# A change to a kernel

A Trainium2 kernel in Tile. Each change is traced through the code before it is run; then its result is given, and at the end why.

## The inputs

From the reference program:

~~~python
D_MODEL = 1024
BATCH = 1
SEQ = 256
DEPTH = 1
HEAD_DIM = 64
BRANCH_HEADS = 6
BRANCH_WIDTH = BRANCH_HEADS * HEAD_DIM
N_BRANCH = 5
MOBA_BLOCK = 256
MOBA_TOPK = 3
MOBA_QCHUNK = 64
DILATED_GROUPS = ((128, 1), (512, 4), (2048, 16))
N_DIL_GROUPS = 3
BAND = 128
FOX_BLOCK = 128
GDN_CHUNK = 64
CONV_K = 4
MEM_LEN = 256
MEM_HEADS = 4
MEM_HEAD_DIM = BRANCH_WIDTH // MEM_HEADS
A_QKV = 3 * BRANCH_WIDTH
B_QK = 2 * N_DIL_GROUPS * BRANCH_WIDTH
B_V = BRANCH_WIDTH
C_QKV = 3 * BRANCH_WIDTH
C_F = BRANCH_HEADS
D_QKV = 3 * BRANCH_WIDTH
D_BETA = BRANCH_HEADS
D_DECAY = BRANCH_HEADS
E_Q = BRANCH_WIDTH
Z_W = N_BRANCH * BRANCH_WIDTH
MERGE_W = N_BRANCH * D_MODEL
IN_SPLIT_SIZES = (A_QKV, B_QK, B_V, C_QKV, C_F, D_QKV, D_BETA, D_DECAY, E_Q, Z_W, MERGE_W)
D_IN = A_QKV + B_QK + B_V + C_QKV + C_F + D_QKV + D_BETA + D_DECAY + E_Q + Z_W + MERGE_W
DEEPNORM_ALPHA = (2 * DEPTH) ** 0.25
DEEPNORM_BETA = (8 * DEPTH) ** -0.25
NEG = -1e30
LN_EPS = 1e-5
RMS_EPS = 1e-6
def setup_inputs(seed: int = 0) -> dict:
    key = jax.random.key(seed)
    ks = jax.random.split(key, 16)
    nrm = jax.random.normal
    x = nrm(ks[0], (BATCH, SEQ, D_MODEL), jnp.float32)
    mem = nrm(ks[1], (BATCH, MEM_LEN, D_MODEL), jnp.float32)
    mem_ln_g = 1.0 + 0.02 * nrm(ks[2], (D_MODEL,), jnp.float32)
    mem_ln_b = 0.02 * nrm(ks[3], (D_MODEL,), jnp.float32)
    w_in = nrm(ks[4], (DEPTH, D_MODEL, D_IN), jnp.float32) * D_MODEL ** -0.5
    b_in = 0.02 * nrm(ks[5], (DEPTH, D_IN), jnp.float32)
    conv_w = nrm(ks[6], (DEPTH, CONV_K, D_QKV), jnp.float32) * CONV_K ** -0.5
    a_log = jnp.log(jax.random.uniform(ks[7], (DEPTH, BRANCH_HEADS), jnp.float32, 1.0, 16.0))
    dt = jnp.exp(jax.random.uniform(ks[8], (DEPTH, BRANCH_HEADS), jnp.float32, np.log(1e-3), np.log(1e-1)))
    dt_bias = dt + jnp.log(-jnp.expm1(-dt))
    gdn_norm_w = 1.0 + 0.02 * nrm(ks[9], (DEPTH, HEAD_DIM), jnp.float32)
    w_mem_kv = nrm(ks[10], (DEPTH, D_MODEL, 2 * BRANCH_WIDTH), jnp.float32) * D_MODEL ** -0.5
    w_branch = nrm(ks[11], (DEPTH, N_BRANCH, BRANCH_WIDTH, D_MODEL), jnp.float32) * (BRANCH_WIDTH ** -0.5 * DEEPNORM_BETA)
    w_out = nrm(ks[12], (DEPTH, D_MODEL, D_MODEL), jnp.float32) * (D_MODEL ** -0.5 * DEEPNORM_BETA)
    ln_g = 1.0 + 0.02 * nrm(ks[13], (DEPTH, D_MODEL), jnp.float32)
    ln_b = 0.02 * nrm(ks[14], (DEPTH, D_MODEL), jnp.float32)
    return {'x': x, 'mem': mem, 'mem_ln_g': mem_ln_g, 'mem_ln_b': mem_ln_b, 'w_in': w_in, 'b_in': b_in, 'conv_w': conv_w, 'a_log': a_log, 'dt_bias': dt_bias, 'gdn_norm_w': gdn_norm_w, 'w_mem_kv': w_mem_kv, 'w_branch': w_branch, 'w_out': w_out, 'ln_g': ln_g, 'ln_b': ln_b}
def setup_inputs(seed=0):
    import zlib
    import numpy as np
    out = dict(_drawn_inputs(seed))
    spreads = {}
    factors = {'mem': 5.7,
     'mem_ln_g': 8.0,
     'mem_ln_b': 24.464,
     'b_in': 8.0,
     'a_log': 2.93,
     'gdn_norm_w': 64.0,
     'w_mem_kv': 5.579,
     'ln_g': 7.523,
     'ln_b': 7.871}
    for name, (base, spread) in spreads.items():
        noise = np.random.default_rng([zlib.crc32(name.encode()), seed]).standard_normal(out[name].shape)
        drawn = base * np.exp(spread * noise) if base else spread * noise
        out[name] = jnp.asarray(drawn.astype(out[name].dtype))
    for name, factor in factors.items():
        out[name] = (out[name] * factor).astype(out[name].dtype)
    return out
~~~

## The kernel

This version passes the check below. Parts that the changes do not touch are left out, as marked.

~~~python
from contextlib import ExitStack
import numpy as np
import concourse.bass as bass
import concourse.tile as tile
from concourse import mybir
from concourse._compat import with_exitstack
F32 = mybir.dt.float32
F32R = mybir.dt.float32r
AF = mybir.ActivationFunctionType
ALU = mybir.AluOpType
AX = mybir.AxisListType
P = 128
S = 256
D = 1024
KD = 8
BW = 384
H = 6
HD = 64
NB = 5
BIG = 1.0e30
ALPHA = 2.0 ** 0.25
LN_EPS = 1e-5
RMS_EPS = 1e-6
MAGIC = 1.5 * 2.0 ** 17
QSCALE = {"cq": -0.125, "aq": -0.125, "bq0": -0.125, "bq1": -0.125, "bq2": -0.125, "eq": 96.0 ** -0.5}
ORDER = ("dk dq cq dv ck zc av za ak zd aq bq0 bk0 bk2 bq1 merge_a bk1 bv"
         " merge_c zb bq2 ze eq mk mv merge_d merge_b merge_e").split()
MERGES = [n for n in ORDER if n.startswith("merge")]
STREAMS = "base c levels solve b a gate_d cross norm".split()
LIVES = 2, 2, 1, 2
SIDE, GAP, LD, SA, NRAW, NHI = 3, 1, 4, 1, 7, 3
CW, WARM, NPR, FINE, LATE = 6, 7, 7, 1, 4
FM = (["dq", "dk", "dv", "zc", "cq", "ck", "za", "aq", "ak", "zb"]
      + ["bq0", "bk0", "bq1", "bk1", "bq2", "bk2", "ze", "eq", "mk", "zd"])
TM = ["av", "bv", "mv"]
BR = {"a": 0, "b": 1, "c": 2, "d": 3, "e": 4}
C_ID, C_TRI, C_ONE, C_LO, C_MA, C_MG1, C_MG2, C_MG3 = (
    0, 128, 256, 384, 385, 769, 1153, 1537)
C_N = 1921
def _consts():
    i = np.arange(P)
    c = np.zeros((P, C_N), np.float32)
    c[:, C_ID:C_ID + P] = np.eye(P)
    c[:, C_TRI:C_TRI + P] = i[:, None] <= i[None, :]
    c[:, C_ONE:C_ONE + P] = 1.0
    def mask(ok):
        m = np.where(ok, 0.0, BIG)
        return np.concatenate([m[:P, :P], m[P:, :]], axis=1)
    t = np.arange(S)
    d = t[:, None] - t[None, :]
    c[:, C_MA:C_MA + 384] = mask(d >= 0)
    c[:, C_MG1:C_MG1 + 384] = mask((d >= 0) & (d <= 128))
    c[:, C_MG2:C_MG2 + 384] = mask((d >= 0) & (d % 4 == 0) & (d <= 512))
    c[:, C_MG3:C_MG3 + 384] = mask((d >= 0) & (d % 16 == 0) & (d <= 2048))
    c[:, C_LO] = -(i % 32 >= 16).astype(np.float32)
    return c
@with_exitstack
def kernel_body(ctx: ExitStack, tc: tile.TileContext, T: dict, out: bass.AP):
    nc = tc.nc
    cpool = ctx.enter_context(tc.tile_pool(name="cpool", bufs=1))
    wpool = ctx.enter_context(tc.tile_pool(name="wpool", bufs=3))
    f3 = ctx.enter_context(tc.tile_pool(name="f3", bufs=16))
    big = ctx.enter_context(tc.tile_pool(name="big", bufs=2))
    sp = ctx.enter_context(tc.tile_pool(name="sp", bufs=4))
    ps = ctx.enter_context(tc.tile_pool(name="ps", bufs=2, space=bass.MemoryType.PSUM))
    dr = ctx.enter_context(tc.tile_pool(name="dr", bufs=1, space=bass.MemoryType.DRAM))
    V_, A_, PE, G_ = nc.vector, nc.scalar, nc.tensor, nc.gpsimd
    uid = [0]
    def nm(s):
        uid[0] += 1
        return f"{s}_{uid[0]}"
    def bigt(shape, dt=F32):
        return big.tile(shape, dt, tag="big", name=nm("big"))
    def f3t(dt=F32, shape=(P, 3, S)):
        return f3.tile(list(shape), dt, tag="f3", name=nm("f3"))
    def spt(tag, shape, dt=F32, bufs=None):
        return sp.tile(list(shape), dt, tag=tag, name=nm(tag), bufs=bufs)
    def ct(name, shape, dt=F32):
        return cpool.tile(list(shape), dt, name=name)
    def pst(tag, shape, bufs):
        return ps.tile(list(shape), F32, tag=tag, name=nm(tag), bufs=bufs)
    def mmps(shape=(P, S)):
        return pst("mm", shape, 3)
    def lgps():
        return pst("lg", (P, 2, 512), 1)
    def tpps(shape):
        return pst("tp", shape, 2)
    def avps(shape):
        return pst("av", shape, 1)
    def split(hi, lo, src):
        A_.activation(hi, src, AF.Copy)
        V_.tensor_tensor(lo, src, hi.bitcast(F32), op=ALU.subtract)
    def mm3(pt, lh, ll, rh, rl, first, last, keep=False):
        for l, r, start, stop in ((lh, rh, first, False), (lh, rl, False, False), (ll, rh, False, last)):
            ins = PE.matmul(pt, l, r, start=start, stop=stop)
            if keep:
                tc.keep_in_program_order(ins)
    def together(*products):
        for pt, l, r, start, stop in products:
            PE.matmul(pt, l, r, start=start, stop=stop)
    HR = (slice(0, 64), slice(64, 128))
    xhi, xlo = ct("xhi", (P, KD, S), F32R), ct("xlo", (P, KD, S), F32R)
    cst = ct("cst", (P, C_N))
    vb, vcb = ct("vb", (P, 2, BW)), ct("vcb", (P, BW + 18))
    bcol = ct("bcol", (P, T["bcol"].shape[1]))
    cw, cwh = ct("cw", (P, 9, 4)), ct("cwh", (P, 9, 4))
    adt, gnw, mgb = ct("adt", (P, 12)), ct("gnw", (P, 1)), ct("mgb", (P, 2, KD))
    yacc = ct("yacc", (P, KD, S))
    sc, fg, ngt, beta = ct("sc", (P, 2, 18)), ct("fg", (P, 2, 18)), ct("ngt", (P, 2, 18)), ct("beta", (P, 2, 6))
    R = {}
    def K(o, n=P):
        return cst[:, o:o + n]
    ident = K(C_ID)
    def b_col(name, m):
        i = FM.index(name) * 3 + m
        return bcol[:, i:i + 1]
    units = []
    class Unit:
        def __init__(self, src, n, chunks, after=None, before=None, parts=1):
            self.src, self.n, self.chunks, self.after, self.before = src, n, chunks, after, before
            self.parts = [slice(i * n // parts, (i + 1) * n // parts) for i in range(parts)]
        def load(self):
            self.r = wpool.tile([P, 1024], F32, tag="raw", name=nm("raw"), bufs=NRAW)
            for i, p in enumerate(self.parts):
                if self.before is not None:
                    self.before[0](i, len(self.parts))
                nc.sync.dma_start(self.r[:, p], self.src[:, p])
        def split(self):
            self.h = wpool.tile([P, 1024], F32R, tag="hi", name=nm("hi"), bufs=NHI)
            self.l = wpool.tile([P, 1024], F32R, tag="lo", name=nm("lo"), bufs=NHI)
            for i, p in enumerate(self.parts):
                if self.before is not None:
                    self.before[1](i, len(self.parts))
                split(self.h[:, p], self.l[:, p], self.r[:, p])
    def need(name):
        while name is not None and name not in done:
            assert side
            tick[0] += 1
            stepper(side, SIDE)
    def fm_unit(src, evac, a=None):
        st = {}
        def chunk(u, k0, k1):
            if k0 == 0:
                need(a)
                st["p"] = mmps()
            ahi, alo = (xhi, xlo) if a is None else (R["mhi"], R["mlo"])
            h, l = (t[:, :u.n].rearrange("p (k c) -> p k c", k=KD) for t in (u.h, u.l))
            for k in range(k0, k1):
                mm3(st["p"], h[:, k], l[:, k], ahi[:, k], alo[:, k], k == 0, k == KD - 1)
        units.append(Unit(src, 1024, [lambda u: chunk(u, 0, 3), lambda u: chunk(u, 3, 6), lambda u: chunk(u, 6, 8)],
                          lambda: evac(st["p"])))
    def fm_block(name, evac, a=None):
        w = T["wf"][FM.index(name)]
        for m in range(3):
            fm_unit(w[:, m * 1024:(m + 1) * 1024], lambda p, m=m: evac(p, m, b_col(name, m)), a)
    def tm_block(w, n, evac, a=None, before=None):
        st = {}
        def chunk(u, i, kk):
            ahi, alo = (xhi, xlo) if a is None else (R["mhi"], R["mlo"])
            if i == 0 and kk == 0:
                st["p"] = [mmps((P, n)) for _ in range(2)]
            h, l = (t[:, :u.n].rearrange("p (k c) -> p k c", k=2) for t in (u.h, u.l))
            k = 2 * i + kk
            for t in range(2):
                ts = slice(t * P, (t + 1) * P)
                mm3(st["p"][t], ahi[:, k, ts], alo[:, k, ts], h[:, kk], l[:, kk], k == 0, k == KD - 1)
        def after():
            for t in range(2):
                evac(st["p"][t], t)
        for i in range(4):
            units.append(Unit(w[:, i * 2 * n:(i + 1) * 2 * n], 2 * n,
                              [lambda u, i=i: chunk(u, i, 0), lambda u, i=i: chunk(u, i, 1)],
                              after if i == 3 else None,
                              None if before is None else [lambda j, n, i=i, f=f: f(i, j, n) for f in before],
                              2 if before is not None and i < FINE else 1))
    done = set()
    held = [0]
    side = []
    def flag(name):
        done.add(name)
    tick, ready = [0], {}
    def stepper(gens, n, force=False):
        k = 0
        for g in list(gens):
            if k == n:
                break
            if not force and ready.get(id(g), 0) > tick[0]:
                continue
            try:
                d = next(g)
                if d is not False:
                    k += 1
                    ready[id(g)] = tick[0] + (GAP if d is None else d)
            except StopIteration:
                gens.remove(g)
    def wait(*names):
        while not all(n in done for n in names):
            yield False
    xraw = {}
    def load_x(i, j, n):
        if i % 2 == 0 and j == 0:
            xraw["t"] = wpool.tile([P, 4, S], F32, tag="raw", name=nm("raw"), bufs=NRAW)
        w = 2 // n
        o = 2 * i + w * j
        xraw[i, j] = xraw["t"][:, o % 4:o % 4 + w]
        nc.sync.dma_start(xraw[i, j], T["xT"][:, o:o + w])
    def split_x(i, j, n):
        w = 2 // n
        o = 2 * i + w * j
        split(xhi[:, o:o + w], xlo[:, o:o + w], xraw[i, j])
    def evac_c(p, t):
        if t == 0:
            R["vc"] = f3t(shape=(P, 2, BW))
        if t == 0:
            need("consts")
        V_.tensor_tensor(sc[:, t], p[:, BW:], vcb[:, BW:], op=ALU.add)
        V_.tensor_tensor(R["vc"][:, t], p[:, 0:BW], vcb[:, 0:BW], op=ALU.add)
        if t == 1:
            flag("sc")
    tm_block(T["wcs"], BW + 18, evac_c, before=(load_x, split_x))
    def consts():
        for _ in range(CW):
            yield 1
        nc.sync.dma_start(vcb, T["vcb"].to_broadcast([P, BW + 18]))
        nc.sync.dma_start(bcol, T["bcol"])
        nc.sync.dma_start(cw, T["convw"])
        nc.sync.dma_start(adt, T["adt"].to_broadcast([P, 12]))
        nc.sync.dma_start(cst[:, :C_MA], T["cst"][:, :C_MA])
        flag("consts")
# ... lines 230 to 234 left out
    def scalars():
        yield from wait("sc")
        nc.sync.dma_start(cst[:, C_MA:], T["cst"][:, C_MA:])
        nc.sync.dma_start(gnw, T["gnw"])
        nc.sync.dma_start(mgb, T["mgb"])
        nc.sync.dma_start(vb, T["vb"].to_broadcast([P, 2, BW]))
        V_.tensor_scalar(cwh, cw, 0.5, None, op0=ALU.mult)
        hb = bcol[:, 3 * len(FM):]
        V_.tensor_scalar(hb, hb, 0.5, None, op0=ALU.mult)
# ... lines 244 to 258 left out
        A_.activation(e, e, AF.Exp, scale=-1.0)
        V_.tensor_scalar(beta, beta, 1.0, None, op0=ALU.add)
# ... lines 261 to 263 left out
        V_.tensor_scalar(s1, e, 2.0, None, op0=ALU.add)
        V_.reciprocal(s1, s1)
        V_.tensor_tensor(s1, s1, e, op=ALU.mult)
        V_.tensor_tensor(s2, s1, s1, op=ALU.mult)
# ... lines 268 to 270 left out
        V_.scalar_tensor_tensor(lpf, lpf, 2.0, s1, op0=ALU.add, op1=ALU.mult)
        V_.scalar_tensor_tensor(lpf, af, 0.0, lpf, op0=ALU.max, op1=ALU.add)
# ... lines 273 to 279 left out
        pt = tpps((P, 2, 18))
# ... lines 281 to 283 left out
        p2 = tpps((18, S))
# ... lines 285 to 290 left out
        R["gscr"] = dr.tile([18, S], F32, name="gscr")
# ... lines 292 to 295 left out
    def d_block(key, name):
        ci = FM.index(name) * 3
        def conv(xp, m):
            yield from wait("bias")
            w = cwh[:, ci + m]
            y = spt("yc", (P, S), bufs=2)
# ... lines 302 to 311 left out
        def evac(p, m, b):
            if m == 0:
                dconv[key] = f3t()
            while len(convs) + busy[0] > 2:
                tick[0] += 1
                stepper(side[:2], 1)
            xp = spt("xp", (P, S + 3), bufs=3)
            V_.memset(xp[:, 0:3], 0.0)
            A_.activation(xp[:, 3:], p, AF.Identity, bias=b)
            convs.append(conv(xp, m))
        fm_block(name, evac)
    convs, busy = [], [0]
    def conv_stream():
        while ("v", 2) not in done:
            if convs:
                busy[0] = 1
                yield from convs.pop(0)
                busy[0] = 0
            yield False
    def d_front():
# ... lines 332 to 334 left out
        for qi, key in ((1, "k"), (0, "q")):
            yield from wait((key, 2))
            for t in range(2):
                pt = tpps((P, 3, P))
# ... lines 339 to 345 left out
        V_.tensor_scalar(ssd, ssd, RMS_EPS, None, op0=ALU.add)
        yield from wait("scalars", ("v", 2))
        A_.activation(sqd, ssd, AF.Sqrt)
        V_.reciprocal(cj, ssd[:, 1])
        V_.tensor_tensor(cj, cj, beta, op=ALU.mult)
        yield
        V_.reciprocal(rq, sqd[:, 0])
        V_.tensor_scalar(rq, rq, 0.125, None, op0=ALU.mult)
        W = R["V"] = f3t(shape=(P, 2, 6, HD))
# ... lines 355 to 360 left out
        AT, PT = bigt([P, 18, P]), bigt([P, 18, P])
        R["AT"], R["PT"] = AT, PT
        Gs = {}
        def rows(m):
            for h in (2 * m, 2 * m + 1):
                Gs[h] = G = spt("gr", (P, 2, S), bufs=2)
                for x in range(2):
                    r0 = 6 + 6 * x + h
                    nc.sync.dma_start(G[:, x], R["gscr"][r0:r0 + 1].to_broadcast([P, S]))
# ... lines 370 to 373 left out
        def pair(m):
            hs = (2 * m, 2 * m + 1)
            Es = []
            for h in hs:
                E = spt("pr", (P, 3, P), bufs=NPR)
                G = Gs.pop(h)
                V_.scalar_tensor_tensor(E[:, 0:2], G[:, 0], ngt[:, 0, 6 + h:7 + h], G[:, 1], op0=ALU.add, op1=ALU.add)
                V_.scalar_tensor_tensor(E[:, 2], G[:, 0, P:], ngt[:, 1, 6 + h:7 + h], G[:, 1, P:], op0=ALU.add, op1=ALU.add)
                G_.affine_select(E[:, 0::2], E[:, 0::2], pattern=[[0, 2], [1, P]], compare_op=ALU.is_ge,
                                 fill=-BIG, base=0, channel_multiplier=-1)
                Es.append(E)
                yield
            if m < 2:
                rows(m + 1)
            k, q = dconv["k"][:, m], dconv["q"][:, m]
            for i, (rhs, dst) in enumerate(((k, AT), (q, PT))):
                lg = lgps()[:, :, :384].rearrange("p x (b c) -> p x b c", b=3)
                together(*[(lg[:, x, 0:2], k[HR[x], 0:P], rhs[HR[x]], True, True) for x in range(2)],
                         *[(lg[:, x, 2], k[HR[x], P:], rhs[HR[x], P:], True, True) for x in range(2)])
                if i == 0:
                    yield
                    for x, h in enumerate(hs):
                        E = Es[x]
                        A_.activation(E[:, 0:2], E[:, 0:2], AF.Exp, bias=ngt[:, 0, 12 + h:13 + h])
                        A_.activation(E[:, 2], E[:, 2], AF.Exp, bias=ngt[:, 1, 12 + h:13 + h])
                yield
                for x, h in enumerate(hs):
                    pt, E = lg[:, x], Es[x]
                    V_.scalar_tensor_tensor(dst[:, h:h + 13:12], pt[:, 0:2], cj[:, 0, h:h + 1], E[:, 0:2], op0=ALU.mult, op1=ALU.mult)
                    V_.scalar_tensor_tensor(dst[:, 6 + h], pt[:, 2], cj[:, 1, h:h + 1], E[:, 2], op0=ALU.mult, op1=ALU.mult)
                    yield
# ... lines 405 to 407 left out
    def d_base():
        yield from wait("AT")
        AT = R["AT"]
        ascr = dr.tile([8, 12, 16, 16], F32, name="ascr")
# ... lines 412 to 437 left out
        for src in (t16, u16):
            scr = dr.tile([8, 12, 16, 16], F32, name=nm("scr"))
# ... lines 440 to 452 left out
    def d_levels():
        yield from wait("base")
        AT, Tc, Uc = R["AT"], R["Tc"], R["Uc"]
        y = tpps((P, 12, 16))
# ... lines 457 to 497 left out
    def d_solve():
        yield from wait("levels")
        AT, PT, Uc, V = R["AT"], R["PT"], R["Uc"], R["V"]
        W = f3t(shape=(P, 2, 6, HD))
# ... lines 502 to 526 left out
        live = [solve(0), solve(1)]
# ... lines 528 to 532 left out
        lg = lgps()[:, :, :384].rearrange("p t (h d) -> p t h d", h=6)
# ... lines 534 to 557 left out
    def z_block(br):
        def evac(p, m, b):
            if m == 0:
                R["z" + br] = f3t()
            o = R["z" + br]
            zh = spt("zh", (P, S), bufs=2)
            A_.activation(zh, p, AF.Identity, bias=b, scale=0.5)
            th = spt("th", (P, S), bufs=3)
            A_.activation(th, zh, AF.Tanh)
            V_.scalar_tensor_tensor(o[:, m], th, 1.0, zh, op0=ALU.add, op1=ALU.mult)
            if m == 2:
                flag("z" + br)
        fm_block("z" + br, evac)
    def gate(oT, zs, m, dst, scalar=None):
        g = spt("og", (P, S), bufs=2)
        if scalar is None:
            V_.tensor_tensor(g, oT, zs[:, m], op=ALU.mult)
        else:
            V_.scalar_tensor_tensor(g, oT, scalar, zs[:, m], op0=ALU.mult, op1=ALU.mult)
        yield
        split(dst[0][:, m], dst[1][:, m], g)
    def proj_qk(name, scale):
        def evac(p, m, b):
            if m == 0:
                R[name] = f3t()
            A_.activation(R[name][:, m], p, AF.Identity, bias=b, scale=1.0 if scale is None else scale)
            if m == 2:
                flag(name)
        fm_block(name, evac)
    def proj_v(name, i):
        def evac(p, t):
            if t == 0:
                R[name] = f3t(shape=(P, 2, BW))
            V_.tensor_tensor(R[name][:, t], p, vb[:, i], op=ALU.add)
            if t == 1:
                flag(name)
        tm_block(T["wt"][TM.index(name)], BW, evac)
    SL = ((0, slice(0, P)), (1, slice(P, 384)))
    def attend(br, groups, vname, maskf, width):
        yield from wait("z" + br, vname)
        v, zs = R[vname], R["z" + br]
        dst = R["og" + br] = (f3t(F32R), f3t(F32R))
        ng = len(groups)
        def pair(m):
            mx, sm_ = [[spt(n, (P, 2, ng), bufs=6) for _ in range(2)] for n in ("mx", "sm")]
            L = [[], []]
            for g, (qn, kn) in enumerate(groups):
                yield from wait(qn, kn)
                q, k = R[qn][:, m], R[kn][:, m]
                mk = yield from maskf(m, g)
                lg = lgps()
                pts = [lg[:, x, :384] for x in range(2)]
                together(*[(pts[x][:, 0:P], q[HR[x], 0:P], k[HR[x], 0:P], True, True) for x in range(2)],
                         *[(pts[x][:, P:], q[HR[x], P:], k[HR[x]], True, True) for x in range(2)])
                for x in range(2):
                    l = spt("pr", (P, 384), bufs=NPR)
                    for t, sl in SL:
                        V_.tensor_tensor_reduce(l[:, sl], pts[x][:, sl], mk[x][:, sl], 1.0, 3.0e38, ALU.add, ALU.min, mx[x][:, t, g:g + 1])
                    L[x].append(l)
                yield
            mms = []
            for x in range(2):
                if ng > 1:
                    mm_ = spt("mm", (P, 2), bufs=4)
                    V_.tensor_reduce(mm_, mx[x], axis=AX.X, op=ALU.min)
                else:
                    mm_ = mx[x][:, :, 0]
                mms.append(mm_)
            yield
            for g in range(ng):
                for x in range(2):
                    l = L[x][g]
                    for t, sl in SL:
                        A_.activation(l[:, sl], l[:, sl], AF.Exp, bias=mms[x][:, t:t + 1], scale=-1.0, accum_out=sm_[x][:, t, g:g + 1])
                    yield
                    if g:
                        V_.tensor_tensor(L[x][0], L[x][0], l, op=ALU.add)
            for x in range(2):
                rs = spt("rs", (P, 2), bufs=4)
                if ng > 1:
                    V_.tensor_reduce(rs, sm_[x], axis=AX.X, op=ALU.add)
                    V_.reciprocal(rs, rs)
                else:
                    V_.reciprocal(rs, sm_[x][:, :, 0])
                l = L[x][0]
                for t, sl in SL:
                    V_.tensor_scalar(l[:, sl], l[:, sl], rs[:, t:t + 1], None, op0=ALU.mult)
            yield
            lg = lgps()[:, :, :384]
            for x in range(2):
                for i in range(3):
                    PE.transpose(lg[:, x, i * P:(i + 1) * P], L[x][0][:, i * P:(i + 1) * P], ident)
            yield
            pT = spt("pT", (P, 2, 3, P), bufs=2)
            A_.activation(pT.rearrange("p x i c -> p x (i c)"), lg, AF.Copy)
            yield
            av = avps((P, S))
            vs = [slice((2 * m + x) * HD, (2 * m + x + 1) * HD) for x in range(2)]
            together(*[(av[HR[x]], v[:, 0, vs[x]], pT[:, x, 0:2], True, False) for x in range(2)],
                     *[(av[HR[x], P:], v[:, 1, vs[x]], pT[:, x, 2], False, True) for x in range(2)])
            yield
            yield from gate(av, zs, m, dst)
        todo = [pair(m) for m in range(3)]
        live = []
        while todo or live:
            while todo and len(live) < width:
                live.append(todo.pop(0))
            stepper(live, width)
            yield 1
        flag("og" + br)
    def mask_c(m, g):
        mfs = [spt("mf", (P, 384), bufs=4) for _ in range(2)]
        for h, mf in zip((2 * m, 2 * m + 1), mfs):
            nc.sync.dma_start(mf[:, P:], R["gscr"][h:h + 1].to_broadcast([P, S]))
        yield
        yield
        yield
        for h, mf in zip((2 * m, 2 * m + 1), mfs):
            V_.scalar_tensor_tensor(mf[:, 0:P], mf[:, P:2 * P], ngt[:, 0, h:h + 1], K(C_MA), op0=ALU.add, op1=ALU.add)
            V_.scalar_tensor_tensor(mf[:, P:], mf[:, P:], ngt[:, 1, h:h + 1], K(C_MA + P, S), op0=ALU.add, op1=ALU.add)
        return mfs
    def mask_s(o):
        def f(m, g):
            return [K(o[g], 384)] * 2
            yield
        return f
    st, mv, rstd = ct("st", (P, 2, 2, 6)), ct("mv", (P, 2, 2)), ct("rstd", (P, 2))
    def mem_norm():
        yield from wait("bk2", "od")
        held[0] = 2
        yield
        yield
        yield
        yield
        mr = [wpool.tile([P, 1024], F32, tag="raw", name=nm("raw"), bufs=NRAW) for _ in range(2)]
        for t in range(2):
            nc.sync.dma_start(mr[t], T["mem"][t * P:(t + 1) * P])
        for _ in range(6):
            yield
        for t in range(2):
            for c in range(2):
                V_.bn_stats(st[:, t, c], mr[t][:, c * 512:(c + 1) * 512])
                yield
            V_.bn_aggr(mv[:, t], st[:, t].rearrange("p c s -> p (c s)"))
        V_.tensor_scalar(rstd, mv[:, :, 1], LN_EPS, None, op0=ALU.add)
        yield
        A_.activation(rstd, rstd, AF.Sqrt)
        yield
        V_.reciprocal(rstd, rstd)
        for t in range(2):
            V_.tensor_scalar(mr[t], mr[t], mv[:, t, 0:1], rstd[:, t:t + 1], op0=ALU.subtract, op1=ALU.mult)
        yield
        mhi, mlo = R["mhi"], R["mlo"] = bigt([P, KD, S], F32R), bigt([P, KD, S], F32R)
        for k in range(KD):
            pt = tpps((P, S))
            for t in range(2):
                PE.transpose(pt[:, t * P:(t + 1) * P], mr[t][:, k * P:(k + 1) * P], ident)
            yield
            g = spt("og", (P, S), bufs=2)
            V_.tensor_scalar(g, pt, mgb[:, 0, k:k + 1], mgb[:, 1, k:k + 1], op0=ALU.mult, op1=ALU.add)
            split(mhi[:, k], mlo[:, k], g)
        held[0] = 0
        flag("mem")
    def evac_k(p, m, b):
        if m == 0:
            R["ke"] = f3t()
        A_.activation(R["ke"][:, m], p, AF.Copy)
        if m == 2:
            kp = R["kp"] = spt("kp", (P, S), bufs=1)
            V_.memset(kp[0:32], 0.0)
            V_.tensor_copy(kp[32:64], p[32:64])
            V_.tensor_copy(kp[64:128], p[64:128])
    def evac_ve(p, t):
        if t == 0:
            R["ve"] = f3t(shape=(P, 2, BW))
        A_.activation(R["ve"][:, t], p, AF.Copy)
        if t == 1:
            flag("ve")
    def token_gate(o, zs, br, scalar=None):
        dst = R["og" + br] = (f3t(F32R), f3t(F32R))
        for m in range(3):
            pt = tpps((P, S))
            for t in range(2):
                PE.transpose(pt[:, t * P:(t + 1) * P], o[:, t, m * P:(m + 1) * P], ident)
            yield
            yield from gate(pt, zs, m, dst, scalar)
        flag("og" + br)
    HQ = [[(0, 0, 96)], [(0, 96, 128), (1, 0, 64)], [(1, 64, 128), (2, 0, 32)], [(2, 0, 128)]]
    def cross():
        yield from wait("ze", "eq", "ve")
        ke, kp, qe, ve = R["ke"], R["kp"], R["eq"], R["ve"]
        oe = f3t(shape=(P, 2, BW))
        avt, smt = {}, {}
        def pair(t, g):
            if g == 0:
                smt[t] = spt("sme", (P, 4), bufs=2)
            lg = lgps()
            hs = (2 * g, 2 * g + 1)
            for x, h in enumerate(hs):
                parts = HQ[h]
                for i, (m, a0, a1) in enumerate(parts):
                    krhs = kp if (h == 3) else ke[:, m]
                    PE.matmul(lg[:, x, :S], qe[a0:a1, m, t * P:(t + 1) * P], krhs[a0:a1], start=i == 0, stop=i == len(parts) - 1)
            yield
            mxe = spt("mxe", (P, 2), bufs=3)
            V_.tensor_reduce(mxe, lg[:, :, :S], axis=AX.X, op=ALU.max, negate=True)
            yield
            pes = []
            for x, h in enumerate(hs):
                pe = spt("pr", (P, S), bufs=NPR)
                A_.activation(pe, lg[:, x, :S], AF.Exp, bias=mxe[:, x:x + 1], accum_out=smt[t][:, h:h + 1])
                pes.append(pe)
            yield
            p2 = tpps((P, 2, 2, P))
            for pe, pt in zip(pes, (p2[:, 0], p2[:, 1])):
                for x in range(2):
                    PE.transpose(pt[:, x], pe[:, x * P:(x + 1) * P], ident)
            yield
            pT = spt("pT", (P, 2, 2, P), bufs=2)
            A_.activation(pT, p2, AF.Copy)
            yield
            if g == 0:
                avt[t] = avps((P, 4, 96))
            for i, h in enumerate(hs):
                for x in range(2):
                    PE.matmul(avt[t][:, h], pT[:, i, x], ve[:, x, h * 96:(h + 1) * 96], start=x == 0, stop=x == 1)
            if g == 1:
                yield
                rse = spt("rse", (P, 4), bufs=2)
                V_.reciprocal(rse, smt[t])
                V_.tensor_tensor(oe[:, t].rearrange("p (h d) -> p h d", h=4), avt[t],
                                 rse[:, :, None].to_broadcast([P, 4, 96]), op=ALU.mult)
        todo = [pair(t, g) for t in range(2) for g in range(2)]
        live = []
        while todo or live:
            while todo and len(live) < LIVES[3]:
                live.append(todo.pop(0))
            stepper(live, LIVES[3])
            yield 1
        yield from token_gate(oe, R["ze"], "e")
    def d_gate():
        yield from wait("od", "zd")
        yield from token_gate(R["od"].rearrange("p t h d -> p t (h d)"), R["zd"], "d", gnw)
    yhl = []
    def merge_branch(br, first, last):
        n = BR[br]
        for d in range(KD):
            st_ = {}
            if last and d == LATE:
                late_units()
            def evac(p, d=d, st_=st_):
                th = st_["th"] = spt("th", (P, S), bufs=3)
                i = 3 * len(FM) + 8 * n + d
                A_.activation(th, p, AF.Tanh, bias=bcol[:, i:i + 1], scale=0.5)
            fm_unit(T["wm"][n][:, d * 1024:(d + 1) * 1024], evac)
            def chunk(u, st_=st_):
                need("og" + br)
                gh, gl = R["og" + br]
                p = st_["p"] = mmps()
                h, l = (t[:, :u.n].rearrange("p (k c) -> p k c", k=3) for t in (u.h, u.l))
                for k in range(3):
                    mm3(p, h[:, k], l[:, k], gh[:, k], gl[:, k], k == 0, k == 2)
            def after(d=d, st_=st_):
                if first:
                    V_.scalar_tensor_tensor(yacc[:, d], st_["th"], 1.0, st_["p"], op0=ALU.add, op1=ALU.mult)
                else:
                    yt = spt("yt", (P, S), bufs=2)
                    V_.scalar_tensor_tensor(yt, st_["th"], 1.0, st_["p"], op0=ALU.add, op1=ALU.mult)
                    (V_ if last else G_).tensor_tensor(yacc[:, d], yacc[:, d], yt, op=ALU.add)
                if last:
                    if d % 3 == 0:
                        yhl.append((f3t(F32R), f3t(F32R)))
                    split(yhl[-1][0][:, d % 3], yhl[-1][1][:, d % 3], yacc[:, d])
            units.append(Unit(T["wb"][n][:, d * 384:(d + 1) * 384], 384, [chunk], after))
    fin = {}
    late = []
    class Late(Unit):
        def split(self):
            self.h, self.l = [f3t(F32R, (P, 512)) for _ in range(2)], [f3t(F32R, (P, 512)) for _ in range(2)]
            for c in range(2):
                split(self.h[c], self.l[c], self.r[:, c * 512:(c + 1) * 512])
    def late_units():
        for k in (6, 7):
            units.append(Late(T["wo"][:, k * 1024:(k + 1) * 1024], 1024, []))
            late.append((units[-1], k))
    def out_units():
        PC = [((0, 512), (512, 1024)), ((0, 512), (512, 768), (768, 1024))]
        def out_mm(u, k, t, i, first, last):
            lo, hi = PC[t][i]
            ts = slice(t * P, (t + 1) * P)
            yh, yl = (y[:, k % 3, ts] for y in yhl[k // 3])
            if k > 5:
                h, l = (x[lo // 512][:, lo % 512:lo % 512 + hi - lo] for x in (u.h, u.l))
            else:
                h, l = u.h[:, lo:hi], u.l[:, lo:hi]
            mm3(fin["p"][t][i][:, :hi - lo], yh, yl, h, l, first, last, keep=not first)
        def chunk(u, k, t):
            if k == 0 and t == 0:
                lg = lgps()
                fin["p"] = [[lg[:, 0], lg[:, 1]],
                            [pst("tp", (P, 512), 2), pst("tp", (P, 512), 2), mmps((P, 512))]]
                warm = spt("warm", (P, 1), bufs=1)
                A_.activation(warm, yhl[2][0][:, 1, 0:1].bitcast(F32), AF.Sqrt, scale=0.0, bias=0.0)
            if k < 3:
                for i in range(len(PC[t])):
                    out_mm(u, k, t, i, k == 0, False)
            elif t == 0:
                late.append((u, k))
        for k in range(6):
            units.append(Unit(T["wo"][:, k * 1024:(k + 1) * 1024], 1024,
                              [lambda u, k=k: chunk(u, k, 0), lambda u, k=k: chunk(u, k, 1)]))
        def finish():
            xres, lngb = R["xres"], R["lngb"]
            st2 = [ct(f"st{t}", (P, len(PC[t]), 6)) for t in range(2)]
            def norm(t):
                V_.bn_aggr(mv[:, t], st2[t].rearrange("p c s -> p (c s)"))
                rs = rstd[:, t:t + 1]
                V_.tensor_scalar(rs, mv[:, t, 1:2], LN_EPS, None, op0=ALU.add)
                A_.activation(rs, rs, AF.Sqrt)
                V_.reciprocal(rs, rs)
                for c, cs in enumerate((slice(0, 512), slice(512, 1024))):
                    o = xres[:, t, cs]
                    V_.scalar_tensor_tensor(o, o, mv[:, t, 0:1], lngb[:, 0, cs], op0=ALU.subtract, op1=ALU.mult)
                    V_.scalar_tensor_tensor(o, o, rs, lngb[:, 1, cs], op0=ALU.mult, op1=ALU.add)
                    (nc.sync, nc.scalar)[c].dma_start(out[t * P:(t + 1) * P, cs], o)
            for t in range(2):
                for i, (lo, hi) in enumerate(PC[t]):
                    for x, (u, k) in enumerate(late):
                        out_mm(u, k, t, i, False, x == len(late) - 1)
                    o = xres[:, t, lo:hi]
                    V_.scalar_tensor_tensor(o, fin["p"][t][i][:, :hi - lo], 0.5, o, op0=ALU.mult, op1=ALU.add)
# ... lines 889 to 891 left out
    def load_res():
        yield from wait("ogd", "ve")
        xres = R["xres"] = bigt([P, 2, D])
        nc.sync.dma_start(xres, T["x"].rearrange("(t p) d -> p t d", p=P))
        lngb = R["lngb"] = bigt([P, 2, D])
        nc.sync.dma_start(lngb, T["lngb"].to_broadcast([P, 2, D]))
        for _ in range(8):
            yield
        for t in range(2):
            A_.activation(xres[:, t], xres[:, t], AF.Copy, scale=ALPHA)
            yield
    def block(n):
        if n in ("dk", "dq", "dv"):
            d_block(n[1], n)
        elif n[0] == "z":
            z_block(n[1])
        elif n in ("av", "bv"):
            proj_v(n, TM.index(n))
        elif n == "mk":
            fm_block(n, evac_k, "mem")
        elif n == "mv":
            tm_block(T["wt"][TM.index(n)], BW, evac_ve, "mem")
        elif n.startswith("merge"):
            merge_branch(n[-1], n == MERGES[0], n == MERGES[-1])
        else:
            proj_qk(n, QSCALE.get(n))
    for n in ORDER:
        block(n)
    out_units()
    flag("vc")
    streams = {
        "base": d_base, "levels": d_levels, "solve": d_solve, "gate_d": d_gate, "norm": mem_norm, "cross": cross,
        "c": lambda: attend("c", [("cq", "ck")], "vc", mask_c, LIVES[0]),
        "a": lambda: attend("a", [("aq", "ak")], "av", mask_s([C_MA]), LIVES[1]),
        "b": lambda: attend("b", [(f"bq{g}", f"bk{g}") for g in range(3)], "bv", mask_s([C_MG1, C_MG2, C_MG3]), LIVES[2]),
    }
    side += [consts(), scalars(), conv_stream(), d_front()] + [streams[n]() for n in STREAMS] + [load_res()]
    nl = ns = 0
    for i, u in enumerate(units):
        while nl < min(len(units), i + 1 + LD) and (nl - ns + held[0] < NRAW):
            units[nl].load()
            nl += 1
        while ns < min(nl, i + 1 + SA):
            units[ns].split()
            ns += 1
        for c in u.chunks:
            c(u)
            tick[0] += 1
            stepper(side, SIDE)
        if u.after is not None:
            u.after()
    assert not side
    fin["finish"]()
def _layout(inp):
    f = np.float32
    x = np.asarray(inp["x"], f)[0]
    w = np.asarray(inp["w_in"], f)[0]
    b = np.asarray(inp["b_in"], f)[0]
    kv = np.asarray(inp["w_mem_kv"], f)[0]
    offs = np.cumsum([0, 1152, 2304, 384, 1152, 6, 1152, 6, 6, 384, 1920, 5120])
    oA, oBqk, oBv, oC, oCf, oD, oBeta, oDec, oE, oZ, oM = offs[:11]
    start = {"aq": oA, "ak": oA + 384, "av": oA + 768, "cq": oC, "ck": oC + 384, "cv": oC + 768,
             "dq": oD, "dk": oD + 384, "dv": oD + 768, "eq": oE, "bv": oBv}
    for g in range(3):
        start[f"bq{g}"] = oBqk + 384 * g
        start[f"bk{g}"] = oBqk + 1152 + 384 * g
    for n, i in BR.items():
        start["z" + n] = oZ + 384 * i
    def cols(name):
        if name == "mk":
            return kv[:, 0:384]
        if name == "mv":
            return kv[:, 384:768]
        return w[:, start[name]:start[name] + 384]
    def fm(m):
        n = m.shape[1] // P
        return m.reshape(KD, P, n, P).transpose(1, 2, 0, 3).reshape(P, n * 1024)
    r = {}
    r["xT"] = x.T.reshape(KD, P, S).transpose(1, 0, 2)
    r["x"] = x
    r["mem"] = np.asarray(inp["mem"], f)[0]
    r["wf"] = np.stack([fm(cols(n)) for n in FM])
    r["wt"] = np.stack([cols(n).reshape(KD, P, 384).transpose(1, 0, 2).reshape(P, 3072) for n in TM])
    wm = np.stack([fm(w[:, oM + 1024 * n:oM + 1024 * (n + 1)]) for n in range(NB)]).reshape(NB, P, KD, 1024)
    wb = np.asarray(inp["w_branch"], f)[0].reshape(NB, 3, P, KD, P).transpose(0, 2, 3, 1, 4).reshape(NB, P, KD, 384)
    r["wm"], r["wb"] = wm.reshape(NB, P, KD * 1024), wb.reshape(NB, P, KD * 384)
    cs = [slice(start["cv"], start["cv"] + 384), slice(oCf, oCf + 6), slice(oDec, oDec + 6), slice(oBeta, oBeta + 6)]
    r["wcs"] = np.concatenate([w[:, s] for s in cs], 1).reshape(KD, P, 402).transpose(1, 0, 2).reshape(P, KD * 402)
    r["vcb"] = np.concatenate([b[s] for s in cs])[None]
    bc = [np.zeros(384, f) if n == "mk" else b[start[n]:start[n] + 384] for n in FM] + [b[oM:oM + 5120]]
    r["bcol"] = np.concatenate(bc).reshape(-1, P).T
    r["vb"] = np.stack([b[start[n]:start[n] + 384] for n in ("av", "bv")])[None]
    r["wo"] = np.asarray(inp["w_out"], f)[0].reshape(KD, P, D).transpose(1, 0, 2).reshape(P, 8192)
    r["convw"] = np.asarray(inp["conv_w"], f)[0].reshape(4, 9, P).transpose(2, 1, 0)
    r["adt"] = np.concatenate([np.asarray(inp["a_log"], f)[0], np.asarray(inp["dt_bias"], f)[0]])[None]
    r["gnw"] = np.concatenate([np.asarray(inp["gdn_norm_w"], f)[0]] * 2)[:, None]
    r["mgb"] = np.stack([np.asarray(inp["mem_ln_g"], f).reshape(KD, P).T, np.asarray(inp["mem_ln_b"], f).reshape(KD, P).T], 1)
    r["lngb"] = np.stack([np.asarray(inp["ln_g"], f)[0], np.asarray(inp["ln_b"], f)[0]])[None]
    r["cst"] = _consts()
    return {k: np.ascontiguousarray(v) for k, v in r.items()}
def kernel(**inputs):
    import concourse.bacc as _bacc
    from concourse.bass_utils import run_bass_kernel_spmd as _run
    nc = _bacc.Bacc("TRN2", target_bir_lowering=False, num_devices=1)
    arrays, T = {}, {}
    for name, a in _layout(inputs).items():
        arrays[f"in_{name}_dram"] = a
        T[name] = nc.dram_tensor(f"in_{name}_dram", a.shape, mybir.dt.from_np(a.dtype), kind="ExternalInput").ap()
    out = nc.dram_tensor("out_0_dram", (S, D), F32, kind="ExternalOutput").ap()
    with tile.TileContext(nc, schedule_with_timeline_sim=True) as tc:
        kernel_body(tc, T, out)
    r = _run(nc, [arrays], core_ids=[0])
    return r.results[0]["out_0_dram"].reshape(1, S, D)
~~~

## The check

Each version is built for the chip and then run in the instruction-level simulator with its race detector on. The run must end, and the outputs must be finite and agree with the reference within bounds. A version can fail by a data race, a semaphore race, a deadlock, NaN or inf, wrong values, a read of memory that it has not written, or a refusal by the build. The simulator fills memory that was never written with NaN and refuses most reads of bytes that still belong to an earlier tile. Tile gives a tile its slot at its first write; tiles of one tag take their slots in the order in which the code first writes them, while other ready work may be reordered; a deadlock over slots is found when the kernel is built.

## Change 1, to the kernel above

~~~diff
--- before.py
+++ after.py
@@ -27,7 +27,7 @@
          " merge_c zb bq2 ze eq mk mv merge_d merge_b merge_e").split()
 MERGES = [n for n in ORDER if n.startswith("merge")]
 STREAMS = "base c levels solve b a gate_d cross norm".split()
-LIVES = 2, 2, 1, 2
+LIVES = 2, 2, 1
 SIDE, GAP, LD, SA, NRAW, NHI = 3, 1, 4, 1, 7, 3
 CW, WARM, NPR, FINE, LATE = 6, 7, 7, 1, 4
 FM = (["dq", "dk", "dv", "zc", "cq", "ck", "za", "aq", "ak", "zb"]
@@ -722,11 +722,6 @@
         if m == 0:
             R["ke"] = f3t()
         A_.activation(R["ke"][:, m], p, AF.Copy)
-        if m == 2:
-            kp = R["kp"] = spt("kp", (P, S), bufs=1)
-            V_.memset(kp[0:32], 0.0)
-            V_.tensor_copy(kp[32:64], p[32:64])
-            V_.tensor_copy(kp[64:128], p[64:128])
     def evac_ve(p, t):
         if t == 0:
             R["ve"] = f3t(shape=(P, 2, BW))
@@ -742,59 +737,64 @@
             yield
             yield from gate(pt, zs, m, dst, scalar)
         flag("og" + br)
-    HQ = [[(0, 0, 96)], [(0, 96, 128), (1, 0, 64)], [(1, 64, 128), (2, 0, 32)], [(2, 0, 128)]]
     def cross():
-        yield from wait("ze", "eq", "ve")
-        ke, kp, qe, ve = R["ke"], R["kp"], R["eq"], R["ve"]
-        oe = f3t(shape=(P, 2, BW))
-        avt, smt = {}, {}
-        def pair(t, g):
-            if g == 0:
-                smt[t] = spt("sme", (P, 4), bufs=2)
+        yield from wait("ze", "eq", "ve", "ogb")
+        ke, qe, ve, zs = R["ke"], R["eq"], R["ve"], R["ze"]
+        dst = R["oge"] = (f3t(F32R), f3t(F32R))
+        HE = [slice(32 * h, 32 * h + 32) for h in range(4)]
+        def tokens(t):
+            ts = slice(t * P, (t + 1) * P)
             lg = lgps()
-            hs = (2 * g, 2 * g + 1)
-            for x, h in enumerate(hs):
-                parts = HQ[h]
-                for i, (m, a0, a1) in enumerate(parts):
-                    krhs = kp if (h == 3) else ke[:, m]
-                    PE.matmul(lg[:, x, :S], qe[a0:a1, m, t * P:(t + 1) * P], krhs[a0:a1], start=i == 0, stop=i == len(parts) - 1)
-            yield
-            mxe = spt("mxe", (P, 2), bufs=3)
-            V_.tensor_reduce(mxe, lg[:, :, :S], axis=AX.X, op=ALU.max, negate=True)
+            pts = [lg[:, 0, :S], lg[:, 1, :S], tpps((P, S)), tpps((P, S))]
+            for m in range(3):
+                together(*[(pts[h], qe[r, m, ts], ke[r, m], m == 0, m == 2) for h, r in enumerate(HE)])
+            yield
+            mxe, sme, rse = [spt(n, (P, 4), bufs=2) for n in ("mxe", "sme", "rse")]
+            V_.tensor_reduce(mxe[:, 0:2], lg[:, :, :S], axis=AX.X, op=ALU.max, negate=True)
+            for h in (2, 3):
+                V_.tensor_reduce(mxe[:, h:h + 1], pts[h], axis=AX.X, op=ALU.max, negate=True)
             yield
             pes = []
-            for x, h in enumerate(hs):
+            for h in range(4):
                 pe = spt("pr", (P, S), bufs=NPR)
-                A_.activation(pe, lg[:, x, :S], AF.Exp, bias=mxe[:, x:x + 1], accum_out=smt[t][:, h:h + 1])
+                A_.activation(pe, pts[h], AF.Exp, bias=mxe[:, h:h + 1], accum_out=sme[:, h:h + 1])
                 pes.append(pe)
-            yield
-            p2 = tpps((P, 2, 2, P))
-            for pe, pt in zip(pes, (p2[:, 0], p2[:, 1])):
+                if h % 2:
+                    yield
+            V_.reciprocal(rse, sme)
+            for h in range(4):
+                V_.tensor_scalar(pes[h], pes[h], rse[:, h:h + 1], None, op0=ALU.mult)
+            yield
+            p2 = lgps().rearrange("p g (h x c) -> p g h x c", h=2, x=2)
+            for h in range(4):
                 for x in range(2):
-                    PE.transpose(pt[:, x], pe[:, x * P:(x + 1) * P], ident)
-            yield
-            pT = spt("pT", (P, 2, 2, P), bufs=2)
-            A_.activation(pT, p2, AF.Copy)
-            yield
-            if g == 0:
-                avt[t] = avps((P, 4, 96))
-            for i, h in enumerate(hs):
+                    PE.transpose(p2[:, h // 2, h % 2, x], pes[h][:, x * P:(x + 1) * P], ident)
+            flag("pe")
+            yield
+            pTs = []
+            for g in range(2):
+                pT = spt("pT", (P, 2, 2, P), bufs=2)
+                A_.activation(pT, p2[:, g], AF.Copy)
+                pTs.append(pT)
+            yield
+            av = avps((P, 3, P))
+            for m in range(3):
                 for x in range(2):
-                    PE.matmul(avt[t][:, h], pT[:, i, x], ve[:, x, h * 96:(h + 1) * 96], start=x == 0, stop=x == 1)
-            if g == 1:
-                yield
-                rse = spt("rse", (P, 4), bufs=2)
-                V_.reciprocal(rse, smt[t])
-                V_.tensor_tensor(oe[:, t].rearrange("p (h d) -> p h d", h=4), avt[t],
-                                 rse[:, :, None].to_broadcast([P, 4, 96]), op=ALU.mult)
-        todo = [pair(t, g) for t in range(2) for g in range(2)]
-        live = []
-        while todo or live:
-            while todo and len(live) < LIVES[3]:
-                live.append(todo.pop(0))
-            stepper(live, LIVES[3])
+                    together(*[(av[r, m], ve[:, x, 96 * h + 32 * m:96 * h + 32 * m + 32], pTs[h // 2][:, h % 2, x], x == 0, x == 1)
+                               for h, r in enumerate(HE)])
+            yield
+            g = spt("pr", (P, 3, P), bufs=NPR)
+            V_.tensor_tensor(g, av, zs[:, :, ts], op=ALU.mult)
+            yield
+            split(dst[0][:, :, ts], dst[1][:, :, ts], g)
+        live, todo = [tokens(0)], [tokens(1)]
+        while live:
+            stepper(live, 2)
+            if todo and "pe" in done:
+                live += todo
+                todo = []
             yield 1
-        yield from token_gate(oe, R["ze"], "e")
+        flag("oge")
     def d_gate():
         yield from wait("od", "zd")
         yield from token_gate(R["od"].rearrange("p t h d -> p t (h d)"), R["zd"], "d", gnw)
@@ -957,12 +957,17 @@
         start[f"bk{g}"] = oBqk + 1152 + 384 * g
     for n, i in BR.items():
         start["z" + n] = oZ + 384 * i
+    pe = np.arange(384).reshape(4, 3, 32).transpose(1, 0, 2).reshape(384)
     def cols(name):
         if name == "mk":
-            return kv[:, 0:384]
+            return kv[:, 0:384][:, pe]
         if name == "mv":
             return kv[:, 384:768]
-        return w[:, start[name]:start[name] + 384]
+        m = w[:, start[name]:start[name] + 384]
+        return m[:, pe] if name in ("eq", "ze") else m
+    def bias(name):
+        v = b[start[name]:start[name] + 384]
+        return v[pe] if name in ("eq", "ze") else v
     def fm(m):
         n = m.shape[1] // P
         return m.reshape(KD, P, n, P).transpose(1, 2, 0, 3).reshape(P, n * 1024)
@@ -973,12 +978,14 @@
     r["wf"] = np.stack([fm(cols(n)) for n in FM])
     r["wt"] = np.stack([cols(n).reshape(KD, P, 384).transpose(1, 0, 2).reshape(P, 3072) for n in TM])
     wm = np.stack([fm(w[:, oM + 1024 * n:oM + 1024 * (n + 1)]) for n in range(NB)]).reshape(NB, P, KD, 1024)
-    wb = np.asarray(inp["w_branch"], f)[0].reshape(NB, 3, P, KD, P).transpose(0, 2, 3, 1, 4).reshape(NB, P, KD, 384)
+    wb = np.asarray(inp["w_branch"], f)[0].copy()
+    wb[BR["e"]] = wb[BR["e"]][pe]
+    wb = wb.reshape(NB, 3, P, KD, P).transpose(0, 2, 3, 1, 4).reshape(NB, P, KD, 384)
     r["wm"], r["wb"] = wm.reshape(NB, P, KD * 1024), wb.reshape(NB, P, KD * 384)
     cs = [slice(start["cv"], start["cv"] + 384), slice(oCf, oCf + 6), slice(oDec, oDec + 6), slice(oBeta, oBeta + 6)]
     r["wcs"] = np.concatenate([w[:, s] for s in cs], 1).reshape(KD, P, 402).transpose(1, 0, 2).reshape(P, KD * 402)
     r["vcb"] = np.concatenate([b[s] for s in cs])[None]
-    bc = [np.zeros(384, f) if n == "mk" else b[start[n]:start[n] + 384] for n in FM] + [b[oM:oM + 5120]]
+    bc = [np.zeros(384, f) if n == "mk" else bias(n) for n in FM] + [b[oM:oM + 5120]]
     r["bcol"] = np.concatenate(bc).reshape(-1, P).T
     r["vb"] = np.stack([b[start[n]:start[n] + 384] for n in ("av", "bv")])[None]
     r["wo"] = np.asarray(inp["w_out"], f)[0].reshape(KD, P, D).transpose(1, 0, 2).reshape(P, 8192)
~~~

### Trace

1. The diff in order.
 - `LIVES` loses its fourth entry.
 - `evac_k` loses the `kp` tile (one memset, two copies).
 - `HQ` goes. `cross` is rewritten: it waits also for "ogb", runs `tokens(0)` and `tokens(1)`, and touches PSUM tags lg, tp, av, sp tags mxe, sme, rse, pr, pT, and two f3 tiles for `R["oge"]`.
 - `_layout` gets the permutation `pe`, applied to mk, eq and ze columns, to the eq and ze biases through `bias`, and to the rows of `wb[BR["e"]]`.

2. Removed names. `LIVES[3]`, `HQ` and `R["kp"]` were used in the old `cross` only, as far as printed. `token_gate` remains for `d_gate`. The only former reader of `kp` was the `h == 3` matmul, which is gone, so nothing printed reads an unwritten key.

3. Do the permuted channels agree? `np.arange(384).reshape(4, 3, 32).transpose(1, 0, 2)` puts old channel 96h+32m+j at new place 128m+32h+j.
 - First, h=0, m=0: 0..31 stays. Middle, h=1, m=2: old 160..191 goes to 288..319, which is chunk 2, partitions 32..63. Last, h=3, m=2: 352..383 stays.
 - `qe[r, m, ts]` and `ke[r, m]` with `r` = 32h..32h+31 thus hold the same 32 dimensions of head h, and m=0..2 covers all 96.
 - mv is not permuted. The code takes columns `96 * h + 32 * m` onward and writes `av[r, m]`, giving the permuted channel.
 - ze is permuted in weight and bias, so `zs[:, :, ts]` lines up. `wb[BR["e"]][pe]` permutes the contraction rows alike, before the reshape to (3, P), on a copy.
 - mk has a zero bias, and `bias` serves every other FM name. The values agree.

4. Logits: are four row tiles placed legally? The Trainium skill's PSUM page says two row tiles must not write one bank at the same time.
 - `lg` is (P, 2, 512) fp32: 2048 bytes per half, two banks. `pts[0]` and `pts[1]` are those halves. `pts[2]` and `pts[3]` are two tp tiles, each padded to its own bank.
 - One row tile h always writes `pts[h]`, so four banks serve four row tiles.
 - Trips m=0,1,2 use start on 0 and stop on 2; interleaving of heads crosses no bank, so no start clears another open group.
 - Operands start at 0, 32, 64, 96 with 32 rows; the tensor engine page lists all four as tile positions. The old code also had an operand at 96 (`(0, 96, 128)`). Legal.

5. Softmax. `mxe[:, 0:2]` is reduced from `lg[:, :, :S]` and columns 2 and 3 from `pts[2]`, `pts[3]`, all before the exps use them. `accum_out` fills all four `sme` columns before `V_.reciprocal(rse, sme)`. Each `pes[h]` is scaled by its own `rse` column. Every negated maximum keeps the exponent at or below 0, so sums are at least about 1 and no inf arises.

6. Transposes and copies. `p2` is the next `lgps()`, split as 2 x (2·2·128=512). Eight 128x128 transposes fill both banks. `A_.activation(pT, p2[:, g])` reads (P,2,2,128) into a like-shaped tile. Head h is at `[h // 2]`, `[h % 2]`, both when written and in `pTs[h // 2][:, h % 2, x]`. All bytes read were written.

7. Do the `av` groups clear each other? `av` is 3·128·4=1536 bytes, one bank. Head h writes quadrant h with M=32, a column tile; all four have K=128, so no differing row tile.
 - In quadrant h the order is (m0,x0 start),(m0,x1),(m1,x0 start),(m1,x1),(m2,...). A start at m1 clears bits, not data, over that quadrant only, when m0 is already complete.
 - Within a `together` call the four starts fall in four different quadrants. No partial sum is lost.
 - Output partition 96 is a listed column position.

8. Gating. `V_.tensor_tensor(g, av, zs[:, :, ts])` has one PSUM and one SBUF input, within the one-PSUM-input rule. `g` is (P,3,P), 1536 bytes, equal to the existing largest pr tile. `split` writes disjoint halves ts of `dst`; t=0 and t=1 together fill all 256 columns of each m. `flag("oge")` follows the end of both generators, and merge_e does `need("oge")`.

9. Can slots lock?
 - PSUM lg: tokens(0) writes logits, exps read them, then `p2`. `flag("pe")` comes with `p2` emitted; `todo` joins afterwards. At the next tick `stepper(live, 2)` runs tokens(0) first, emitting the pT copies, then tokens(1) takes its `lgps()`. Its wait leads only to ACT copies behind earlier transposes.
 - tp: tokens takes both slots; a `d_gate` transpose next waits for reduces and exps that need no later PE work. In the other direction a `d_gate` tile is released by its gate multiply. No cycle.
 - pr: seven slots. tokens(0) takes four, tokens(1) four, and a g each. tokens(1) starts with the tokens(0) transposes already emitted, so those four are freed without depending on tokens(1).
 - Other holders of pr: attend b could hold six, and 6+4 exceeds seven; `wait("ze", "eq", "ve", "ogb")` keeps it out. attend a and c are over, since merge_a and merge_c `need` them before mv. d_front's tiles precede "od", which `mem_norm` waits for before "mem", and mv needs "mem".
 - pT: two slots; tokens(1) needs them only after the tokens(0) `av` matmuls, several steps ahead.

10. Does the new wait stall the builder loop? ogb depends on zb, bv, bq and bk, all projected before mv, and merge_b needs it before merge_e. `need("oge")` then steps cross. `todo` is emptied on "pe", which tokens(0) sets before it ends, so tokens(1) cannot be dropped.

11. Space. f3 loses `oe` and gains nothing: the two `dst` tiles existed in `token_gate`. kp goes, while mxe, sme and rse are 16-byte tiles. At the end 6 yhl, 8 late and 2 oge make 16, the count of f3, unchanged. PSUM tags stay 3+2+2+1=8 banks.

12. Weighing: no fault was found. The riskiest new access is the 32-row logit matmuls of four heads in flight together; it closes on `pts = [lg[:, 0, :S], lg[:, 1, :S], tpps((P, S)), tpps((P, S))]`, one bank per row tile. A smaller doubt is slot order with `d_gate`, which shows no cycle in the printed lines. The forecast is a pass.

Verdict before the run: it passes the check (chance of passing: 88 in 100).

### Result

The version passed the check. It also gave the right result on a Trainium2 chip.

## Why change 1 passed

A near version deadlocked:

~~~text
DeadlockException: Deadlock detected!
Tile pr_809_4688 (needed by I-4689, InstActivation from kernel.py::760) is waiting for a slot of tag 'pr' of pool 'sp' (bufs=7); all of that tag's slots are held by pr_762_4498, pr_763_4501, pr_799_4657, pr_800_4659, pr_801_4661, pr_802_4663, pr_808_4686.
Tile tp_790_4608 (needed by I-4612, InstMatmult from kernel.py::100) is waiting for a slot of tag 'tp' of pool 'ps' (bufs=2); all of that tag's slots are held by tp_787_4593, tp_789_4607.
Tile hi_925_5328 (needed by I-5330, InstActivation from kernel.py::91) is waiting for a slot of tag 'hi' of pool 'wpool' (bufs=3); all of that tag's slots are held by hi_900_5191, hi_910_5243, hi_920_5295.
[cut]
~~~

From that version to this one:

~~~diff
--- before.py
+++ after.py
@@ -28,5 +28,5 @@
 MERGES = [n for n in ORDER if n.startswith("merge")]
 STREAMS = "base c levels solve b a gate_d cross norm".split()
-LIVES = 2, 2, 1, 2
+LIVES = 2, 2, 1
 SIDE, GAP, LD, SA, NRAW, NHI = 3, 1, 4, 1, 7, 3
 CW, WARM, NPR, FINE, LATE = 6, 7, 7, 1, 4
@@ -739,5 +739,5 @@
         flag("og" + br)
     def cross():
-        yield from wait("ze", "eq", "ve")
+        yield from wait("ze", "eq", "ve", "ogb")
         ke, qe, ve, zs = R["ke"], R["eq"], R["ve"], R["ze"]
         dst = R["oge"] = (f3t(F32R), f3t(F32R))
@@ -770,4 +770,5 @@
                 for x in range(2):
                     PE.transpose(p2[:, h // 2, h % 2, x], pes[h][:, x * P:(x + 1) * P], ident)
+            flag("pe")
             yield
             pTs = []
@@ -787,7 +788,10 @@
             yield
             split(dst[0][:, :, ts], dst[1][:, :, ts], g)
-        live = [tokens(0), tokens(1)]
+        live, todo = [tokens(0)], [tokens(1)]
         while live:
-            stepper(live, LIVES[3])
+            stepper(live, 2)
+            if todo and "pe" in done:
+                live += todo
+                todo = []
             yield 1
         flag("oge")
~~~

The easiest place to break was tag `pr`: seven slots (`NPR` is 7), while each `tokens(t)` must hold four exp tiles, `pes`, before its transposes can free any. Two generators side by side can ask for eight; `attend` for branch b adds up to six.

The near version started both at once, `live = [tokens(0), tokens(1)]`, without waiting for "ogb". Its message says `pr_809_4688`, needed by an activation, found all seven slots held. The name order fits likely two older tiles of branch b (`pr_762_4498`, `pr_763_4501`), two each from both generators (`pr_799_4657` to `pr_802_4663`), and a third of `tokens(0)` (`pr_808_4686`). The fourth, likely `pr_809_4688`, would read the logits in `tp_787_4593`, so that PSUM slot also stays held and `tp_790_4608` waits. The message as cut does not show what kept the two tiles of branch b; in the code they are freed by transposes into tag `lg`, whose one slot `p2` of `tokens(0)` also needs.

Here `flag("pe")` stands after the transposes of `tokens(0)`, and `if todo and "pe" in done:` admits `tokens(1)` only then: the first four tiles have their last readers already in the program. `wait("ze", "eq", "ve", "ogb")` keeps the tiles of branch b out. The slot rule comes from the message and the stated behaviour of Tile; the tile counts come from the code. Either line alone was not run.

The trace in hindsight. Step 9 decided it: seven `pr` slots, four tiles per generator, branch b kept out by "ogb", and the second generator admitted after the first one's transposes. The near version's message confirms that shortage of `pr` was the real risk. One detail of step 9 is loose: the `tm_block` of mv does not itself call `need`; the units of mk, earlier in `ORDER`, call it for "mem", so the order that the step relies on holds. Step 12 ranked the risks wrongly: it put the logit matmuls first and did not name `pr`. Step 9 rests in part on left-out lines: whether `d_solve` or the hidden part of `d_front` takes `pr` tiles is not printed, though "od" precedes the cross branch through `mem_norm`. The result settles the doubt about `d_gate` and the `tp` slots for this build. The chip run gave the right result with the four 32-row logit matmuls.

To carry over. When a Tile generator gathers several tiles of one tag before any can be freed, add up what all live generators hold against `bufs`, and where the sum is larger, raise `bufs` or check that a second one is admitted only after the first one's freeing instructions are emitted.
